# A change to a kernel

A Trainium2 kernel in raw Bass. Each change is traced through the code before it is run; then its result is given, and at the end why.

## The reference

~~~python
import jax, jax.numpy as jnp
from jax import lax
import numpy as np
D_MODEL = 1024
BATCH = 1
SEQ = 1024
DEPTH = 1
PLE_DIM = 256
RWKV_WIDTH = 512
RWKV_HEAD = 64
RWKV_HEADS = RWKV_WIDTH // RWKV_HEAD
DECAY_LORA = 64
AAA_LORA = 64
GATE_LORA = 128
GMLP_WIDTH = D_MODEL - RWKV_WIDTH
GMLP_HEADS = 8
GMLP_HEAD = GMLP_WIDTH // GMLP_HEADS
CHUNK = 128
D_FF = 2816
RMS_EPS = 1e-6
LN_EPS = 1e-5
GN_EPS = 64e-5
RWKV_COLS = 3 * RWKV_WIDTH + DECAY_LORA + AAA_LORA + GATE_LORA
IN_COLS = RWKV_COLS + 2 * GMLP_WIDTH
RWKV_SPLITS = (RWKV_WIDTH, 2 * RWKV_WIDTH, 3 * RWKV_WIDTH,
               3 * RWKV_WIDTH + DECAY_LORA, 3 * RWKV_WIDTH + DECAY_LORA + AAA_LORA)
kernel_name = 'hybrid_rwkv7_chunked_gmlp_macaron_ple'
def rms_norm(x, g):
    xf = x.astype(jnp.float32)
    y = xf * lax.rsqrt(jnp.mean(xf * xf, axis=-1, keepdims=True) + RMS_EPS)
    return (y * g.astype(jnp.float32)).astype(x.dtype)
def layer_norm(x, g, b, eps):
    xf = x.astype(jnp.float32)
    mu = jnp.mean(xf, axis=-1, keepdims=True)
    var = jnp.mean(jnp.square(xf - mu), axis=-1, keepdims=True)
    y = (xf - mu) * lax.rsqrt(var + eps)
    return (y * g.astype(jnp.float32) + b.astype(jnp.float32)).astype(x.dtype)
def swiglu(x, w1, w3, w2):
    return (jax.nn.silu(x @ w1) * (x @ w3)) @ w2
def token_shift(z, mu):
    z_prev = jnp.pad(z[:, :-1], ((0, 0), (1, 0), (0, 0)))
    return z + (z_prev - z) * mu
def rwkv7_recurrence(r, decay, k, v, kk, a):
    B, T, H, N = r.shape
    def step(S, inp):
        r_t, d_t, k_t, v_t, kk_t, a_t = inp
        sa = jnp.einsum('bhvk,bhk->bhv', S, -kk_t)
        S = (S * d_t[:, :, None, :]
             + sa[..., None] * (kk_t * a_t)[:, :, None, :]
             + v_t[..., None] * k_t[:, :, None, :])
        y_t = jnp.einsum('bhvk,bhk->bhv', S, r_t)
        return S, y_t
    xs = (jnp.moveaxis(r, 1, 0), jnp.moveaxis(decay, 1, 0), jnp.moveaxis(k, 1, 0),
          jnp.moveaxis(v, 1, 0), jnp.moveaxis(kk, 1, 0), jnp.moveaxis(a, 1, 0))
    S0 = jnp.zeros((B, H, N, N), jnp.float32)
    _, y = lax.scan(step, S0, xs)
    return jnp.moveaxis(y, 0, 1)
def rwkv7_group(z, mu, w0, w_decay, a0, w_aaa, w_gate, k_k, k_a, r_k, gn_g, gn_b):
    B, T, _ = z.shape
    H, N = RWKV_HEADS, RWKV_HEAD
    z = token_shift(z, mu)
    r, k, v, zw, za, zg = jnp.split(z, RWKV_SPLITS, axis=-1)
    logw = -jax.nn.softplus(-(w0 + jnp.tanh(zw) @ w_decay)) - 0.5
    decay = jnp.exp(-jnp.exp(logw.astype(jnp.float32)))
    a = jax.nn.sigmoid(a0 + za @ w_aaa)
    g = jax.nn.sigmoid(zg) @ w_gate
    kk = (k * k_k).reshape(B, T, H, N).astype(jnp.float32)
    kk = kk / jnp.maximum(jnp.linalg.norm(kk, axis=-1, keepdims=True), 1e-12)
    k = k * (1.0 + (a - 1.0) * k_a)
    hd = lambda t: t.reshape(B, T, H, N).astype(jnp.float32)
    r4, k4, v4, a4, d4 = hd(r), hd(k), hd(v), hd(a), hd(decay)
    y = rwkv7_recurrence(r4, d4, k4, v4, kk, a4)
    y = layer_norm(y, gn_g.reshape(H, N), gn_b.reshape(H, N), GN_EPS)
    y = y + jnp.sum(r4 * k4 * r_k.astype(jnp.float32), axis=-1, keepdims=True) * v4
    return (y.reshape(B, T, RWKV_WIDTH) * g).astype(z.dtype)
def chunked_sgu_group(z, ln_g, ln_b, w_s, b_s):
    B, T, _ = z.shape
    u, v = jnp.split(jax.nn.gelu(z, approximate=False), 2, axis=-1)
    v = layer_norm(v, ln_g, ln_b, LN_EPS)
    v = v.reshape(B, T // CHUNK, CHUNK, GMLP_HEADS, GMLP_HEAD)
    causal = jnp.tril(jnp.ones((CHUNK, CHUNK), dtype=bool))
    ws = jnp.where(causal[None], w_s, jnp.zeros_like(w_s))
    mixed = jnp.einsum('hts,bcshd->bcthd', ws, v) + b_s.T[None, None, :, :, None]
    return u * mixed.reshape(B, T, GMLP_WIDTH)
def setup_inputs(seed: int = 0) -> dict:
    key = jax.random.key(seed)
    ks = jax.random.split(key, 40)
    L, D = DEPTH, D_MODEL
    def nrm(k, shape, scale):
        return jax.random.normal(k, shape, jnp.float32) * scale
    def gain(k, shape):
        return 1.0 + nrm(k, shape, 0.05)
    return {
        'x': nrm(ks[0], (BATCH, SEQ, D), 1.0),
        'p': nrm(ks[1], (DEPTH, BATCH, SEQ, PLE_DIM), 1.0),
        'norm_ffn1': gain(ks[2], (L, D)),
        'ffn1_w1': nrm(ks[3], (L, D, D_FF), D ** -0.5),
        'ffn1_w3': nrm(ks[4], (L, D, D_FF), D ** -0.5),
        'ffn1_w2': nrm(ks[5], (L, D_FF, D), D_FF ** -0.5),
        'norm_mix': gain(ks[6], (L, D)),
        'w_in': nrm(ks[7], (L, D, IN_COLS), D ** -0.5),
        'shift_mu': jax.random.uniform(ks[8], (L, RWKV_COLS), jnp.float32),
        'rwkv_w0': jax.random.uniform(ks[9], (L, RWKV_WIDTH), jnp.float32, -6.5, -1.5),
        'rwkv_w_decay': nrm(ks[10], (L, DECAY_LORA, RWKV_WIDTH), 0.1 * DECAY_LORA ** -0.5),
        'rwkv_a0': nrm(ks[11], (L, RWKV_WIDTH), 0.1),
        'rwkv_w_aaa': nrm(ks[12], (L, AAA_LORA, RWKV_WIDTH), AAA_LORA ** -0.5),
        'rwkv_w_gate': nrm(ks[13], (L, GATE_LORA, RWKV_WIDTH), GATE_LORA ** -0.5),
        'rwkv_k_k': 0.85 + nrm(ks[14], (L, RWKV_WIDTH), 0.05),
        'rwkv_k_a': 1.0 + nrm(ks[15], (L, RWKV_WIDTH), 0.05),
        'rwkv_r_k': nrm(ks[16], (L, RWKV_HEADS, RWKV_HEAD), 0.1),
        'rwkv_gn_g': gain(ks[17], (L, RWKV_WIDTH)),
        'rwkv_gn_b': nrm(ks[18], (L, RWKV_WIDTH), 0.02),
        'sgu_ln_g': gain(ks[19], (L, GMLP_WIDTH)),
        'sgu_ln_b': nrm(ks[20], (L, GMLP_WIDTH), 0.02),
        'sgu_w_s': nrm(ks[21], (L, GMLP_HEADS, CHUNK, CHUNK), 0.5 * CHUNK ** -0.5),
        'sgu_b_s': 1.0 + nrm(ks[22], (L, GMLP_HEADS, CHUNK), 0.1),
        'w_out': nrm(ks[23], (L, D, D), D ** -0.5),
        'norm_ffn2': gain(ks[24], (L, D)),
        'ffn2_w1': nrm(ks[25], (L, D, D_FF), D ** -0.5),
        'ffn2_w3': nrm(ks[26], (L, D, D_FF), D ** -0.5),
        'ffn2_w2': nrm(ks[27], (L, D_FF, D), D_FF ** -0.5),
        'norm_ple': gain(ks[28], (L, D)),
        'w_ple_gate': nrm(ks[29], (L, D, D), D ** -0.5),
        'w_ple': nrm(ks[30], (L, PLE_DIM, D), PLE_DIM ** -0.5),
        'norm_final': gain(ks[31], (D,)),
    }
def reference(x, p, norm_ffn1, ffn1_w1, ffn1_w3, ffn1_w2, norm_mix, w_in, shift_mu,
              rwkv_w0, rwkv_w_decay, rwkv_a0, rwkv_w_aaa, rwkv_w_gate, rwkv_k_k, rwkv_k_a,
              rwkv_r_k, rwkv_gn_g, rwkv_gn_b, sgu_ln_g, sgu_ln_b, sgu_w_s, sgu_b_s, w_out,
              norm_ffn2, ffn2_w1, ffn2_w3, ffn2_w2, norm_ple, w_ple_gate, w_ple, norm_final):
    h = x
    for i in range(DEPTH):
        h = h + 0.5 * swiglu(rms_norm(h, norm_ffn1[i]), ffn1_w1[i], ffn1_w3[i], ffn1_w2[i])
        n = rms_norm(h, norm_mix[i])
        z = n @ w_in[i]
        y_rwkv = rwkv7_group(z[..., :RWKV_COLS], shift_mu[i], rwkv_w0[i], rwkv_w_decay[i],
                             rwkv_a0[i], rwkv_w_aaa[i], rwkv_w_gate[i], rwkv_k_k[i],
                             rwkv_k_a[i], rwkv_r_k[i], rwkv_gn_g[i], rwkv_gn_b[i])
        y_sgu = chunked_sgu_group(z[..., RWKV_COLS:], sgu_ln_g[i], sgu_ln_b[i],
                                  sgu_w_s[i], sgu_b_s[i])
        y = jnp.concatenate([y_rwkv, y_sgu], axis=-1)
        h = h + y @ w_out[i]
        h = h + 0.5 * swiglu(rms_norm(h, norm_ffn2[i]), ffn2_w1[i], ffn2_w3[i], ffn2_w2[i])
        gate = jax.nn.sigmoid(rms_norm(h, norm_ple[i]) @ w_ple_gate[i])
        h = h + gate * (p[i] @ w_ple[i])
    return rms_norm(h, norm_final)
_drawn_inputs = setup_inputs
def setup_inputs(seed=0):
    import zlib
    import numpy as np
    out = dict(_drawn_inputs(seed))
    spreads = {}
    factors = {'rwkv_w_decay': 8.0,
     'rwkv_a0': 4.992,
     'rwkv_k_k': 3.709,
     'rwkv_k_a': 3.522,
     'rwkv_gn_g': 3.786,
     'rwkv_gn_b': 8.0,
     'sgu_ln_g': 8.0,
     'sgu_ln_b': 30.392,
     'norm_ffn2': 3.569,
     'norm_ple': 56.784}
    for name, (base, spread) in spreads.items():
        noise = np.random.default_rng([zlib.crc32(name.encode()), seed]).standard_normal(out[name].shape)
        drawn = base * np.exp(spread * noise) if base else spread * noise
        out[name] = __import__('jax').numpy.asarray(drawn.astype(out[name].dtype))
    for name, factor in factors.items():
        out[name] = (out[name] * factor).astype(out[name].dtype)
    return out
~~~

## The kernel

This version passes the check below. Parts that the changes do not touch are left out, as marked.

~~~python
from contextlib import ExitStack
import numpy as np
import concourse.bass as bass
from concourse import mybir
F32 = mybir.dt.float32
F32R = mybir.dt.float32r
U32 = mybir.dt.uint32
ALU = mybir.AluOpType
ACT = mybir.ActivationFunctionType
AX_X = mybir.AxisListType.X
P = 128
NB = 512
RAW_SLOTS = 3
SPLIT_SLOTS = 6
UNIT = 1024
MIX_CONSTS = 12
class Stage:
    def __init__(self, name, iters, body, first_unit, ring, start, raw_ring, unit=UNIT):
        self.name, self.iters, self.body, self.first = name, iters, body, first_unit
        self.ring, self.start, self.raw_ring, self.unit = ring, start, raw_ring, unit
        self.end = first_unit + iters * body
    def raw_at(self, j):
        if self.raw_ring == RAW_SLOTS:
            return (j % RAW_SLOTS) * self.unit
        return RAW_SLOTS * UNIT - 2 * self.unit + (j % 2) * self.unit
# ... lines 26 to 31 stand in the diff
    T, D = x.shape[1], x.shape[2]
    F = io["ffn1_w1"].shape[2]
    KD = D // P
    HALVES = T // NB
    TT = T // P
    FT = F // P
    PLE = p.shape[3]
    KP = PLE // P
    IN_COLS = io["w_in"].shape[2]
    assert D == UNIT and HALVES == 2 and FT % 2 == 0 and IN_COLS % (2 * P) == 0
    stages, unit = {}, 0
    for name, iters, body, ring, start, raw_ring, width in (
        ("ffn1", FT // 2, 6, SPLIT_SLOTS, 0, RAW_SLOTS, UNIT),
# ... lines 45 to 51 stand in the diff
    G = RWKV_HEADS = io["rwkv_r_k"].shape[1]
    HD = io["rwkv_r_k"].shape[2]
    RW = RWKV_HEADS * HD
# ... lines 55 to 62 left out
    with ExitStack() as ctx:
# ... lines 64 to 67 left out
        hT = sb("hT", [P, KD, T])
# ... lines 69 to 78 left out
        ident = sb("ident", [P, P])
# ... lines 80 to 92 left out
        rms_eps = sb("rms_eps", [P, 1])
        psum = ctx.enter_context(nc.psum_tensor("psum", [P, 8, NB], F32))
# ... lines 95 to 98 left out
        rstd = sb("rstd", [P, TT])
# ... lines 100 to 102 left out
        with ExitStack() as ffn_phase:
            hidH = sb("hidH", [P, 2, T], F32R, ffn_phase)
            hidL = sb("hidL", [P, 2, T], F32R, ffn_phase)
            silu = sb("silu", [P, 2, NB], F32, ffn_phase)
            hid = sb("hid", [P, 2, NB], F32, ffn_phase)
            p_at = nc.sbuf_base
        with ExitStack() as result_phase:
            outs = sb("outs", [P, 4, D], F32, result_phase)
        gain_rows = nc.alloc_sbuf_tensor_at("gain_rows", [P, D], F32, offset=p_at - 2 * NB * 4)
        pTH = nc.alloc_sbuf_tensor_at("pTH", [P, KP, T], F32R, offset=p_at)
# ... lines 113 to 119 stand in the diff
                  [sq_at, sq_at + 8 * NB * 4],
                  [aH_at, aH_at + KD * T * 4],
                  [raw_at, raw_at + UNIT * 4]]
# ... lines 123 to 211 left out
        raw_ready = {n: [sem(f"raw_ready_{n}{i}") for i in range(s.raw_ring)] for n, s in stages.items()}
        high_done = sem("high_done")
        w_split = sem("w_split")
        w_free = sem("w_free")
        const_ready = sem("const_ready")
        made = sem("made")
        x_ready = [sem(f"x_ready{i}") for i in range(TT // 2)]
# ... lines 219 to 223 left out
        tiles = HALVES * KD
        SUMMED_BY_POOL = ("ffn1", "mix", "ple")
        NORM_PER = dict(squared=tiles, summed=tiles, spread=HALVES, rooted=HALVES, inverted=HALVES,
                        high=tiles, ready=tiles)
        norm = {k: sem(f"norm_{k}") for k in NORM_PER}
        tile_squared = sem("tile_squared")
        tile_summed = sem("tile_summed")
        def in_tiles(name, count):
            return {"ffn1": 0, "ffn2": KD, "final": KD + tiles}[name] + count
        def in_norm(name, k, count):
            if k in ("squared", "summed"):
                return max(SUMMED_BY_POOL.index(name) * tiles - KD, 0) + count
            return NORMS.index(name) * NORM_PER[k] + count
        ffn = {}
        for n in ("ffn1", "ffn2"):
            ffn[n] = {k: sem(f"{n}_{k}") for k in
                      ("up", "scaled", "silued", "banks_free", "product", "high", "hid_ready", "down", "added")}
        pT = {k: sem(f"p_{k}") for k in ("loaded", "turned", "high", "ready")}
# ... lines 242 to 247 stand in the diff
            return (1 if m >= 2 else 0) if last else m % 2
        win = {k: sem(f"w_in_{k}") for k in ("done", "copied")}
        z_stored = [sem("z_stored0"), sem("z_stored1")]
# ... lines 251 to 273 left out
        def at(name, c, k=None):
# ... lines 275 to 277 left out
        def columns_of(w, m, k):
            return io[w][0].rearrange("(k p) c -> p k c", p=P)[:, :k, bass.ts(m, P)]
        def rows_of(w, m):
            return io[w][0][bass.ts(m, P), :]
        def store_result(engine, t):
            engine.wait_ge(fin["copied"], 2 * t + 2)
            engine.dma_start(out[0, t * P:(t + 1) * P, :], outs[:, t % 4, :]).then_inc(fin[f"stored{t % 4}"], 16)
        block = ctx.enter_context(nc.Block())
        @block.sync
        def _(sp):
            def tile_source(s, i, j):
                if s.name in io_w:
                    w1, w3, w2 = io_w[s.name]
                    m = i * 2 + (j // 2 if j < 4 else j - 4)
                    if j < 4:
# ... lines 293 to 299 stand in the diff
            def load_chunk(c):
                sp.wait_ge(ev["shifted"], at("shifted", c - 1))
                sp.dma_start(zc[:], z_scratch[0:SHIFTED * P, bass.ds(c * C, C + 1)]
# ... lines 303 to 308 left out
            for s in stages.values():
# ... lines 310 to 315 left out
                with sp.Fori(0, s.iters) as i:
                    for j in range(s.body):
                        u = i * s.body + (s.first + j)
                        sp.wait_ge(w_split, u + (1 + RAW_SLOTS - s.raw_ring))
                        slot = s.raw_at(j)
                        dst = raw[:, slot:slot + UNIT]
                        src = tile_source(s, i, j)
                        if len(src.shape) == 3:
                            dst = dst.rearrange("p (k c) -> p k c", c=P)
                        ready = raw_ready[s.name][j % s.raw_ring]
                        sp.dma_start(dst, src).then_inc(ready, 16)
# ... lines 327 to 334 stand in the diff
        @block.gpsimd
        def _(pool):
            pool.sem_inc(w_split, RAW_SLOTS)
            pool.memset(ident[:], 0.0).then_inc(made, 1)
# ... lines 339 to 342 left out
            pool.memset(rms_eps[:], 1e-6).then_inc(made, 1)
# ... lines 344 to 346 left out
            for k, n in PER.items():
                pool.sem_inc(ev[k], 2 * n)
            NORM_OF = {"ffn1": "ffn1", "w_in": "mix", "gate": "ple"}
            def norm_part(name):
                for h in range(HALVES):
                    for k in range(KD):
# ... lines 353 to 355 left out
                        pool.wait_ge(norm["squared"], in_norm(name, "squared", n + 1))
                        if k == 0:
                            pool.tensor_copy(sums[:, h, :], sq[:, n % 4, :]).then_inc(norm["summed"], 1)
                        else:
                            pool.wait_ge(norm["summed"], in_norm(name, "summed", n))
                            pool.tensor_tensor(sums[:, h, :], sums[:, h, :], sq[:, n % 4, :],
                                               ALU.add).then_inc(norm["summed"], 1)
            def mix_constants():
                pool.wait_ge(ffn["ffn1"]["added"], 4 + stages["ffn1"].iters * 2 * KD)
# ... lines 365 to 442 left out
            def pool_rest(c, par, first, last):
# ... lines 444 to 456 left out
                pool.tensor_tensor(heads(bv[:]), heads(v_nat[:]), head_wide(bonus[:, par, :]),
                                   ALU.mult).then_inc(ev["bv"], 1)
                if not last:
                    pool_front(c + 1)
            for s in stages.values():
# ... lines 462 to 472 left out
                def split_tile(i, j, freed):
                    u = i * s.body + (s.first + j)
                    turns = s.body // s.raw_ring
                    landed = (i * turns + (j // s.raw_ring + 1)) * (16 * per)
                    pool.wait_ge(raw_ready[s.name][j % s.raw_ring], landed)
                    pool.wait_ge(w_free, freed)
                    r, w = s.raw_at(j), s.split_at(j)
                    pool.tensor_tensor(wH[:, w:w + s.unit], raw[:, r:r + s.unit],
                                       zero[:].to_broadcast([P, s.unit]), ALU.add).then_inc(high_done, 1)
                    pool.wait_ge(high_done, u + 1)
                    pool.tensor_tensor(wL[:, w:w + s.unit], raw[:, r:r + s.unit],
                                       wH[:, w:w + s.unit].bitcast(F32),
                                       ALU.subtract).then_inc(w_split, 1)
# ... lines 486 to 499 stand in the diff
                    for j in range(s.body):
                        split_tile(i, j, i * s.body + (s.first + j) + (1 + SPLIT_SLOTS - s.ring))
        @block.tensor
        def _(pe):
            pe.sem_inc(w_free, SPLIT_SLOTS)
            def products(acc, wat, actH, actL, first, last):
                pe.matmul(acc, wH[:, wat:wat + P], actH, start=first, stop=False)
                pe.matmul(acc, wH[:, wat:wat + P], actL, start=False, stop=False)
                return pe.matmul(acc, wL[:, wat:wat + P], actH, start=False, stop=last)
            def half(h):
                return slice(h * NB, (h + 1) * NB)
            def turn_vecs():
                pe.wait_ge(const_ready, 16 * len(VECTORS))
                pe.transpose(psum[:, 0, 0:n_rows], vec_rows[:], ident[0:n_rows, 0:n_rows]).then_inc(vecs_turned, 1)
# ... lines 514 to 524 left out
            def spread_sums(name, h):
                if name == "ffn1" and h == 0:
                    pe.wait_ge(x_used_dve, TT)
                    pe.wait_ge(x_used_act, TT)
# ... lines 529 to 539 left out
            def ready(name, h, k):
                pe.wait_ge(norm["ready"], in_norm(name, "ready", h * KD + k + 1))
            def ffn_products(name, st):
                s = ffn[name]
                pe.sem_inc(s["banks_free"], 2)
                pe.sem_inc(s["added"], 4)
                def group(i, first):
                    for f in range(2):
                        for h in range(HALVES):
                            for w in range(2):
# ... lines 550 to 552 left out
                                bank = 2 * h + w
# ... lines 554 to 572 left out
                    for f in range(2):
                        pe.wait_ge(w_split, i * 6 + (st.first + 4 + f + 1 + RAW_SLOTS))
                    for h in range(HALVES):
                        pe.wait_ge(s["hid_ready"], i * 4 + (3 + h))
                        for d in range(KD):
                            bank = 4 + (h * KD + d) % 4
                            pe.wait_ge(s["added"], i * (2 * KD) + (h * KD + d + 1))
# ... lines 580 to 587 left out
            def turn_p():
                pe.wait_ge(pT["loaded"], 16)
                for t in range(TT):
                    if t >= 2:
                        pe.wait_ge(pT["ready"], t - 1)
                    for k in range(KP):
                        m = pe.transpose(psum[:, 6 + t % 2, k * P:(k + 1) * P],
                                         p_rows[:, t, k * P:(k + 1) * P], ident[:])
# ... lines 596 to 605 stand in the diff
                                ready("ple", h, k)
# ... lines 607 to 643 stand in the diff
                    for j in range(2):
                        pe.wait_ge(w_split, i * 2 + (st.first + j + 1 + RAW_SLOTS))
                        for h in range(HALVES):
                            n = 2 * j + h
                            pe.wait_ge(win["copied"], i * 4 + (n + 1))
                            for k in range(KD):
                                if first and j == 0:
                                    ready("mix", h, k)
                                m = products(psum[:, n, :], st.split_at(j) + k * P, aH[:, k, half(h)],
                                             aL[:, k, half(h)], k == 0, k == KD - 1)
                            m.then_inc(win["done"], 1)
                            if first and j == 0:
                                spread_sums("mix", h)
# ... lines 657 to 661 left out
            def w_out_products(st):
                pe.sem_inc(w_out_added, 4)
                def group(i, first, last):
                    for n, (j, h) in enumerate(items(first or last)):
                        pe.wait_ge(w_split, i * 2 + (st.first + j + 1 + RAW_SLOTS))
                        pe.wait_ge(w_out_added, i * 4 + (n + 1))
                        for k in range(KD):
                            if first and j == 0:
                                pe.wait_ge(y_split, h * KD + k + 1)
                            m = products(psum[:, n, :], st.split_at(j) + k * P, aH[:, k, half(h)],
                                         aL[:, k, half(h)], k == 0, k == KD - 1)
                        m.then_inc(w_out_done, 1)
                        if first and n == 1:
                            pe_turn_y(CHUNKS - 1)
# ... lines 676 to 688 left out
            def cols(h):
                return slice(HD * h, HD * h + HD)
            def head_at(slot):
# ... lines 692 to 699 stand in the diff
                    pe.wait_ge(ev["gram_used"], at("gram_used", c - 1, 9))
                    mm(psum[:, 4, :], tanh_w[0:64, :], w_lora[0:64, :]).then_inc(ev["w_raw"], 1)
                    pe.wait_ge(ev["gram_used"], at("gram_used", c - 1))
# ... lines 703 to 883 left out
            ffn_products("ffn1", stages["ffn1"])
            w_in_products(stages["w_in"])
            pe_mix()
# ... lines 887 to 893 stand in the diff
                return slice(h * NB, (h + 1) * NB)
            def load_x():
                def load_rows(c):
# ... lines 897 to 915 left out
            def high(name, gain, h, k):
                act.activation(aH[:, k, half(h)], hT[:, k, half(h)], ACT.Copy,
                               scale=vecs[:, gain + k:gain + k + 1]).then_inc(norm["high"], 1)
            def square(name, h, k):
                n = h * KD + k
                if n >= 4:
                    act.wait_ge(norm["summed"], in_norm(name, "summed", n - 3))
# ... lines 923 to 929 left out
            def root(name, h):
                act.wait_ge(norm["spread"], in_norm(name, "spread", h + 1))
                act.activation(rs[:, h, :], psum[:, 4 + h, :], ACT.Sqrt, bias=rms_eps[:]).then_inc(norm["rooted"], 1)
            def hidden(name, st):
                s = ffn[name]
                def group(i, first):
                    for f in range(2):
                        for h in range(HALVES):
                            n = 2 * f + h
                            if first and f == 0:
                                root(name, h)
                            act.wait_ge(s["scaled"], i * 4 + (n + 1))
                            act.activation(silu[:, h, :], silu[:, h, :], ACT.Silu).then_inc(s["silued"], 1)
                            act.wait_ge(s["product"], i * 4 + (n + 1))
                            act.activation(hidH[:, f, half(h)], hid[:, h, :], ACT.Copy).then_inc(s["high"], 1)
# ... lines 945 to 947 left out
            def after_adds(name, st):
                base = (st.iters - 1) * 2 * KD + 4
                return lambda h, k: act.wait_ge(ffn[name]["added"], base + h * KD + k + 1)
            def split_p():
                for t in range(TT):
                    act.wait_ge(pT["turned"], t + 1)
                    act.activation(pTH[:, :, t * P:(t + 1) * P],
                                   psum[:, 6 + t % 2, 0:PLE].rearrange("p (k c) -> p k c", c=P),
                                   ACT.Copy).then_inc(pT["high"], 1)
            def gate_sigmoid(st):
# ... lines 958 to 973 stand in the diff
                         (w_lora[0:64, :], io["rwkv_w_decay"][0]), (w_lora[64:128, :], io["rwkv_w_aaa"][0]),
                         (w_gate[:], io["rwkv_w_gate"][0]),
                         (ws_rows[:], io["sgu_w_s"][0].rearrange("h t s -> t h s"))]
                for dst, name in ((w0_rows, "rwkv_w0"), (gn_g, "rwkv_gn_g"), (gn_b, "rwkv_gn_b"),
                                  (ln_g, "sgu_ln_g"), (ln_b, "sgu_ln_b")):
                    loads.append((dst[:], io[name][0:1, :].to_broadcast([P, NB])))
# ... lines 980 to 986 left out
            def store_z(st):
                for j in range(2):
                    act.sem_inc(z_stored[j], 16)
                act.wait_ge(mix_made, 1)
                with act.Fori(0, st.iters) as i:
                    for j in range(2):
                        act.wait_ge(z_stored[j], i * 16 + 16)
                        act.sem_inc(zout_free, 1)
                        act.wait_ge(win["copied"], i * 4 + (4 + 2 * j + 2))
# ... lines 996 to 1004 left out
            def act_front(piece, c, par):
                if piece == 0:
# ... lines 1007 to 1010 left out
                    for k in range(KR):
                        m = act.activation(aT[:, k, :], psum[:, 5, k * P:(k + 1) * P], ACT.Sigmoid,
                                           bias=vecs[:, a0 + k:a0 + k + 1])
# ... lines 1014 to 1020 left out
                if piece == 2:
# ... lines 1022 to 1027 left out
                    def tiles(x):
# ... lines 1029 to 1114 left out
            for h in range(HALVES):
# ... lines 1116 to 1118 left out
                act.wait_ge(x_used_dve, (h + 1) * (TT // 2))
                act.wait_ge(x_used_act, (h + 1) * (TT // 2))
# ... lines 1121 to 1138 left out
            n = 4 * (stages["w_out"].iters - 1) + 4
            for h in range(HALVES):
                highs("ffn2", VECTORS["norm_ffn2"], h,
                      lambda h, k: k == 0 and act.wait_ge(w_out_added, n + 2 * h + 2), squares=False)
            hidden("ffn2", stages["ffn2"])
            st_ffn2 = stages["ffn2"]
# ... lines 1145 to 1157 stand in the diff
                return slice(h * NB, (h + 1) * NB)
            def place_x(h):
                for t in range(h * (TT // 2), (h + 1) * (TT // 2)):
                    dve.wait_ge(x_turned, 2 * t + 1)
                    dve.tensor_copy(hT[:, 0:4, t * P:(t + 1) * P],
                                    psum[:, 4 + 2 * (t % 2), :].rearrange("p (k c) -> p k c", c=P)
                                    ).then_inc(x_used_dve, 1)
            def low(name, h, k):
                gain = VECTORS["norm_" + name] + k
                dve.wait_ge(norm["high"], in_norm(name, "high", h * KD + k + 1))
                dve.scalar_tensor_tensor(out=aL[:, k, half(h)], in0=hT[:, k, half(h)],
                                         scalar=vecs[:, gain:gain + 1], in1=aH[:, k, half(h)].bitcast(F32),
                                         op0=ALU.mult, op1=ALU.subtract).then_inc(norm["ready"], 1)
            def sum_square(name, n, hk, slot, h, first, sq=sq):
                if first:
                    dve.sem_inc(tile_squared, 1)
                    dve.tensor_tensor(sums[:, h, :], hk, hk, ALU.mult).then_inc(tile_summed, 1)
                    return
                dve.tensor_tensor(sq[:, slot, :], hk, hk, ALU.mult).then_inc(tile_squared, 1)
                dve.wait_ge(tile_squared, n + in_tiles(name, 0))
                dve.wait_ge(tile_summed, n + in_tiles(name, -1))
                dve.tensor_tensor(sums[:, h, :], sums[:, h, :], sq[:, slot, :], ALU.add).then_inc(tile_summed, 1)
            def invert(name, h):
                dve.wait_ge(norm["rooted"], in_norm(name, "rooted", h + 1))
                dve.reciprocal(rs[:, h, :], rs[:, h, :]).then_inc(norm["inverted"], 1)
                dve.wait_ge(norm["inverted"], in_norm(name, "inverted", h + 1))
            def hidden_and_adds(name, st, next_norm):
                s = ffn[name]
                def group(i, first, last):
# ... lines 1187 to 1224 left out
            def scale_z(st):
                def group(i, first):
                    for j in range(2):
                        dve.wait_ge(zout_free, i * 2 + (j + 1))
                        for h in range(HALVES):
                            n = 2 * j + h
                            dve.wait_ge(win["done"], i * 4 + (n + 1))
                            if h == 1:
                                dve.sem_inc(w_free, 1)
                            if first and j == 0:
                                invert("mix", h)
                            dve.tensor_tensor(zout[:, j, 1 + h * NB:1 + (h + 1) * NB], psum[:, n, :],
                                              rs[:, h, :], ALU.mult).then_inc(win["copied"], 1)
# ... lines 1238 to 1241 left out
                group(st.iters - 1, False)
            def split_p():
                for t in range(TT):
                    dve.wait_ge(pT["high"], t + 1)
                    dve.tensor_tensor(pTL[:, :, t * P:(t + 1) * P],
# ... lines 1247 to 1289 stand in the diff
                    dve.tensor_tensor(wsT[:, 4 * g:4 * g + 4, :],
                                      psum[:, 4 + g, :].rearrange("p (h c) -> p h c", c=P),
                                      strict_incl[:, C:2 * C].unsqueeze(1).to_broadcast([P, 4, C]),
                                      ALU.mult).then_inc(ws_placed, 1)
            def dve_front(piece, c, par, rwkv=True, sgu=True):
# ... lines 1295 to 1311 left out
                if piece == 2 and sgu:
                    dve.wait_ge(ev["v_rs"], at("v_rs", c))
                    dve.tensor_scalar(vn[:], psum[:, 7, :], v_mv[:, 0:1], v_rs[:], ALU.subtract,
                                      ALU.mult).then_inc(ev["v_norm"], 1)
# ... lines 1316 to 1420 left out
            def add_w_out(st):
# ... lines 1422 to 1426 left out
                def group(i, first, last):
                    for n, (j, h) in enumerate(items(first or last)):
                        dve.wait_ge(w_out_done, i * 4 + (n + 1))
                        if frees(n, first or last):
                            dve.sem_inc(w_free, frees(n, first or last))
                        hk = hT[:, bass.ds(i * 2 + j, 1), half(h)].rearrange("p a c -> p (a c)")
                        dve.tensor_tensor(hk, hk, psum[:, n, :], ALU.add).then_inc(w_out_added, 1)
                        dve.wait_ge(w_out_added, i * 4 + (n + 5))
                        sum_square("ffn2", i * 4 + (n + 1), hk, n, h, first and j == 0)
                        if first and n == 0:
                            y_low(1)
                        if last and n == 1:
                            for k in range(KD):
                                low("ffn2", 0, k)
# ... lines 1441 to 1448 left out
            for h in range(HALVES):
# ... lines 1450 to 1454 left out
                dve.wait_ge(x_used_act, (h + 1) * (TT // 2))
                for k in range(KD):
                    low("ffn1", h, k)
            for k in range(KD):
                sum_square("ffn1", k + 1, hT[:, k, half(1)], k % 2, 1, k == 0, hid)
            hidden_and_adds("ffn1", stages["ffn1"], "mix")
            scale_z(stages["w_in"])
            dve_mix()
# ... lines 1463 to 1469 stand in the diff
        'norm_ffn2', 'ffn2_w1', 'ffn2_w3', 'ffn2_w2', 'norm_ple', 'w_ple_gate', 'w_ple', 'norm_final']
def shape_constants(P=128, levels=6):
    row, col = np.arange(P)[:, None], np.arange(P)[None, :]
    mid = row <= P // 2 - 1
    unit = -np.exp(np.float32(-0.5))
# ... lines 1475 to 1498 left out
~~~

## The check

Each version is built for the chip and then run in the instruction-level simulator with its race detector on. The run must end, and the outputs must be finite and agree with the reference within bounds. A version can fail by a data race, a semaphore race, a deadlock, NaN or inf, wrong values, a read of memory that it has not written, or a refusal by the build. The simulator fills memory that was never written with NaN and refuses most reads of bytes that still belong to an earlier tile.

## Change 1, to the kernel above

~~~diff
--- before.py
+++ after.py
@@ -26,6 +26,8 @@
     def split_at(self, j):
         if self.ring == SPLIT_SLOTS:
             return ((self.start + j) % SPLIT_SLOTS) * self.unit
+        if self.ring == 4:
+            return (self.start * UNIT + j * self.unit) if j < 3 else 0
         return self.start * UNIT + (j % 2) * self.unit
 def build(nc, io, out):
     x, p = io["x"], io["p"]
@@ -45,7 +47,7 @@
         ("w_in", IN_COLS // P // 2, 2, 2, 0, 2, UNIT),
         ("w_out", KD // 2, 2, 2, 0, 2, UNIT),
         ("ffn2", FT // 2, 6, SPLIT_SLOTS, 2, RAW_SLOTS, UNIT),
-        ("gate", KD // 2, 2, 2, 2, 2, UNIT + KP * P),
+        ("gate", KD // 4, 4, 4, 2, 2, UNIT + KP * P),
     ):
         stages[name] = Stage(name, iters, body, unit, ring, start, raw_ring, width)
         unit = stages[name].end
@@ -113,7 +115,6 @@
         pTL = nc.alloc_sbuf_tensor_at("pTL", [P, KP, T], F32R, offset=p_at + KP * T * 4)
         p_rows = nc.alloc_sbuf_tensor_at("p_rows", [P, TT, PLE], F32, offset=hid_at)
         assert HALVES * NB == T
-        KB = 1024
         spaces = [[hid_at, nc.sbuf_usable_end],
                   [wH_at + 2 * UNIT * 4, wH_at + 6 * UNIT * 4],
                   [wL_at + 2 * UNIT * 4, wL_at + 6 * UNIT * 4],
@@ -242,6 +243,9 @@
         gate = {k: sem(f"gate_{k}") for k in ("done", "scaled", "sigmoid", "product", "added")}
         gain_ready = sem("gain_ready")
         fin = {k: sem(f"result_{k}") for k in ("turned", "copied", "stored0", "stored1", "stored2", "stored3")}
+        def gate_items(last):
+            return [(j, h) for h in range(HALVES) for j in range(4)] if last else \
+                   [(j, h) for j in range(4) for h in range(HALVES)]
         def items(last):
             return [(0, 0), (1, 0), (0, 1), (1, 1)] if last else [(0, 0), (0, 1), (1, 0), (1, 1)]
         def frees(m, last):
@@ -293,7 +297,7 @@
                         return columns_of((w1, w3)[j % 2], m, KD)
                     return rows_of(w2, m)
                 return columns_of({"w_in": "w_in", "w_out": "w_out", "gate": "w_ple_gate"}[s.name],
-                                  i * 2 + j, KD)
+                                  i * s.body + j, KD)
             def load_u_and_v(c):
                 sp.dma_start(gc[:], z_scratch[SHIFTED * P:ZT * P, bass.ds(c * C + 1, C)]
                              .rearrange("(k p) c -> p k c", p=P)).then_inc(ev["g_loaded"], 16)
@@ -327,8 +331,8 @@
                         if s.name == "gate":
                             sp.dma_start(
                                 raw[:, slot + UNIT:slot + s.unit].rearrange("p (k c) -> p k c", c=P),
-                                columns_of("w_ple", i * 2 + j, KP)).then_inc(ready, 16)
-            for t in range(0, TT, 2):
+                                columns_of("w_ple", i * s.body + j, KP)).then_inc(ready, 16)
+            for t in range(TT):
                 store_result(sp, t)
             for t in range(4):
                 sp.wait_ge(fin[f"stored{t}"], 16 * (TT // 4))
@@ -486,14 +490,14 @@
                 ahead = 4 if s.name == "ffn2" else 2
                 for j in range(ahead):
                     u = s.first + j
-                    split_tile(0, j, {"w_in": u + 1, "gate": s.first + 3}.get(
+                    split_tile(0, j, {"w_in": u + 1, "gate": s.first + 4}.get(
                         s.name, u + 1 + SPLIT_SLOTS - s.ring))
                 if s.name == "w_out":
                     pool_tail(CHUNKS - 1, 1)
                 if s.name in NORM_OF:
                     norm_part(NORM_OF[s.name])
                 for j in range(ahead, s.body):
-                    split_tile(0, j, s.first + j + 1)
+                    split_tile(0, j, s.first + {2: 4, 3: 6}[j] if s.name == "gate" else s.first + j + 1)
                 if s.name == "w_in":
                     mix_constants()
                 with pool.Fori(1, s.iters) as i:
@@ -596,10 +600,11 @@
                     m.then_inc(pT["turned"], 1)
             def gate_products(st):
                 pe.sem_inc(gate["added"], 2)
-                def group(i, first, last):
-                    for m, (j, h) in enumerate(items(last)):
-                        pe.wait_ge(w_split, i * 2 + (st.first + j + 1 + RAW_SLOTS))
-                        pe.wait_ge(gate["added"], i * 4 + (m + 1))
+                for i in range(st.iters):
+                    first, last = i == 0, i == st.iters - 1
+                    for m, (j, h) in enumerate(gate_items(last)):
+                        pe.wait_ge(w_split, i * 4 + (st.first + j + 1 + RAW_SLOTS))
+                        pe.wait_ge(gate["added"], i * 8 + (m + 1))
                         w = st.split_at(j)
                         for k in range(KD):
                             if first and j == 0:
@@ -607,37 +612,32 @@
                             products(psum[:, 2 * (m % 2), :], w + k * P, aH[:, k, half(h)],
                                      aL[:, k, half(h)], k == 0, k == KD - 1)
                         for k in range(KP):
-                            mm_ = products(psum[:, 2 * (m % 2) + 1, :], w + UNIT + k * P,
-                                           pTH[:, k, half(h)], pTL[:, k, half(h)],
-                                           k == 0, k == KP - 1)
-                        mm_.then_inc(gate["done"], 1)
+                            done = products(psum[:, 2 * (m % 2) + 1, :], w + UNIT + k * P,
+                                            pTH[:, k, half(h)], pTL[:, k, half(h)],
+                                            k == 0, k == KP - 1)
+                        done.then_inc(gate["done"], 1)
                         if first and j == 0:
                             spread_sums("ple", h)
-                        if last and m == 2:
+                        if last and m == 4:
                             result_sums(0)
-                group(0, True, False)
-                with pe.Fori(1, st.iters - 1) as i:
-                    group(i, False, False)
-                group(st.iters - 1, False, True)
+                        if last and m >= 5:
+                            turn_result(m - 5)
             def result_sums(h):
-                pe.wait_ge(tile_summed, in_tiles("final", tiles - (2 if h == 0 else 0)))
+                pe.wait_ge(tile_summed, in_tiles("final", tiles - (4 if h == 0 else 0)))
                 for t in range(TT // 2):
                     m = pe.matmul(psum[:, 4 if h == 0 else 0, t:t + 1], sums[:, h, t * P:(t + 1) * P],
                                   inv_width[:], start=True, stop=True)
                 m.then_inc(norm["spread"], 1)
-            def turn_result():
+            def turn_result(t):
                 pe.wait_ge(norm["rooted"], in_norm("final", "rooted", 1))
-                for t in range(TT):
-                    if t == TT // 2:
-                        result_sums(1)
-                    for q in range(2):
-                        bank = 4 + (2 * t + q) % 4
-                        if t >= 2:
-                            pe.wait_ge(fin["copied"], 2 * t + q - 3)
-                        for k in range(4):
-                            m = pe.transpose(psum[:, bank, k * P:(k + 1) * P],
-                                             hT[:, 4 * q + k, t * P:(t + 1) * P], ident[:])
-                        m.then_inc(fin["turned"], 1)
+                for q in range(2):
+                    bank = 4 + (2 * t + q) % 4
+                    if t >= 2:
+                        pe.wait_ge(fin["copied"], 2 * t + q - 3)
+                    for k in range(4):
+                        m = pe.transpose(psum[:, bank, k * P:(k + 1) * P],
+                                         hT[:, 4 * q + k, t * P:(t + 1) * P], ident[:])
+                    m.then_inc(fin["turned"], 1)
             def w_in_products(st):
                 pe.sem_inc(win["copied"], 4)
                 def group(i, first):
@@ -692,8 +692,6 @@
                 return 2 * (slot % 4) + slot // 4
             def mm(out, lhsT, rhs, start=True, stop=True):
                 return pe.matmul(out, lhsT, rhs, start=start, stop=stop)
-            def bank3(b):
-                return psum[:, b, :].rearrange("p (k c) -> p k c", c=P)
             def pe_front(piece, c, par, rwkv=True, sgu=True):
                 if piece == 0 and rwkv:
                     pe.wait_ge(ev["lora_in"], at("lora_in", c, 1))
@@ -887,7 +885,10 @@
             w_out_products(stages["w_out"])
             ffn_products("ffn2", stages["ffn2"])
             gate_products(stages["gate"])
-            turn_result()
+            turn_result(3)
+            result_sums(1)
+            for t in range(4, TT):
+                turn_result(t)
         @block.scalar
         def _(act):
             def half(h):
@@ -958,16 +959,21 @@
                 act.wait_ge(ffn["ffn2"]["added"], 4 + st_ffn2.iters * 2 * KD)
                 act.dma_start(gain_rows[:], io["norm_final"].unsqueeze(0).to_broadcast([P, D])
                               ).then_inc(gain_ready, 16)
-                def group(i, first):
-                    for m in range(4):
-                        if first and m < 2:
+                for i in range(st.iters):
+                    for m in range(8):
+                        if i == 0 and m < 2:
                             root("ple", m)
-                        act.wait_ge(gate["scaled"], i * 4 + (m + 1))
+                        act.wait_ge(gate["scaled"], i * 8 + (m + 1))
                         act.activation(silu[:, m % 2, :], silu[:, m % 2, :],
                                        ACT.Sigmoid).then_inc(gate["sigmoid"], 1)
-                group(0, True)
-                with act.Fori(1, st.iters) as i:
-                    group(i, False)
+                        if i == st.iters - 1 and m == 4:
+                            root_final(0)
+                root_final(1)
+            def root_final(h):
+                act.wait_ge(norm["spread"], in_norm("final", "spread", h + 1))
+                c = h * (TT // 2)
+                act.activation(rstd[:, c:c + TT // 2], psum[:, 4 if h == 0 else 0, 0:TT // 2], ACT.Sqrt,
+                               bias=rms_eps[:]).then_inc(norm["rooted"], 1)
             def load_mix_consts():
                 act.wait_ge(ffn["ffn1"]["added"], 4 + stages["ffn1"].iters * 2 * KD)
                 loads = [(shape_masks[:], io["masks"]),
@@ -1145,13 +1151,6 @@
             for h in range(HALVES):
                 highs("ple", VECTORS["norm_ple"], h, after_adds("ffn2", st_ffn2))
             gate_sigmoid(stages["gate"])
-            for h in range(HALVES):
-                act.wait_ge(norm["spread"], in_norm("final", "spread", h + 1))
-                c = h * (TT // 2)
-                act.activation(rstd[:, c:c + TT // 2], psum[:, 4 if h == 0 else 0, 0:TT // 2], ACT.Sqrt,
-                               bias=rms_eps[:]).then_inc(norm["rooted"], 1)
-            for t in range(1, TT, 2):
-                store_result(act, t)
         @block.vector
         def _(dve):
             def half(h):
@@ -1247,43 +1246,42 @@
                                       psum[:, 6 + t % 2, 0:PLE].rearrange("p (k c) -> p k c", c=P),
                                       pTH[:, :, t * P:(t + 1) * P].bitcast(F32), ALU.subtract).then_inc(pT["ready"], 1)
             def gate_adds(st):
-                def group(i, first, last):
-                    for m, (j, h) in enumerate(items(last)):
+                for i in range(st.iters):
+                    first, last = i == 0, i == st.iters - 1
+                    for m, (j, h) in enumerate(gate_items(last)):
                         s = silu[:, m % 2, :]
-                        dve.wait_ge(gate["done"], i * 4 + (m + 1))
-                        if frees(m, last):
-                            dve.sem_inc(w_free, frees(m, last))
+                        dve.wait_ge(gate["done"], i * 8 + (m + 1))
+                        if first and h == 1:
+                            dve.sem_inc(w_free, 1)
                         if first and j == 0:
                             invert("ple", h)
                         dve.tensor_tensor(s, psum[:, 2 * (m % 2), :], rs[:, h, :],
                                           ALU.mult).then_inc(gate["scaled"], 1)
-                        dve.wait_ge(gate["sigmoid"], i * 4 + (m + 1))
+                        dve.wait_ge(gate["sigmoid"], i * 8 + (m + 1))
                         dve.tensor_tensor(s, s, psum[:, 2 * (m % 2) + 1, :], ALU.mult).then_inc(gate["product"], 1)
-                        dve.wait_ge(gate["product"], i * 4 + (m + 1))
-                        hk = hT[:, bass.ds(i * 2 + j, 1), half(h)].rearrange("p a c -> p (a c)")
+                        dve.wait_ge(gate["product"], i * 8 + (m + 1))
+                        hk = hT[:, i * 4 + j, half(h)]
                         dve.tensor_tensor(hk, hk, s, ALU.add).then_inc(gate["added"], 1)
-                        dve.wait_ge(gate["added"], i * 4 + (m + 3))
-                        sum_square("final", i * 4 + (m + 1), hk, m, h, first and j == 0)
-                group(0, True, False)
-                with dve.Fori(1, st.iters - 1) as i:
-                    group(i, False, False)
-                group(st.iters - 1, False, True)
-            def scale_result():
-                dve.wait_ge(gain_ready, 16)
-                for t in range(TT):
-                    if t % (TT // 2) == 0:
-                        n = 1 + t // (TT // 2)
-                        dve.wait_ge(norm["rooted"], in_norm("final", "rooted", n))
-                        dve.reciprocal(rstd[:, t:t + TT // 2], rstd[:, t:t + TT // 2]).then_inc(norm["inverted"], 1)
-                        dve.wait_ge(norm["inverted"], in_norm("final", "inverted", n))
-                    if t >= 4:
-                        dve.wait_ge(fin[f"stored{t % 4}"], 16 * (t // 4))
-                    for q in range(2):
-                        dve.wait_ge(fin["turned"], 2 * t + q + 1)
-                        dve.scalar_tensor_tensor(out=outs[:, t % 4, q * NB:(q + 1) * NB],
-                                                 in0=psum[:, 4 + (2 * t + q) % 4, :], scalar=rstd[:, t:t + 1],
-                                                 in1=gain_rows[:, q * NB:(q + 1) * NB],
-                                                 op0=ALU.mult, op1=ALU.mult).then_inc(fin["copied"], 1)
+                        dve.wait_ge(gate["added"], i * 8 + (m + 3))
+                        sum_square("final", i * 8 + (m + 1), hk, m % 4, h, first and j == 0)
+                        if last and m >= 5:
+                            scale_result(m - 5)
+            def scale_result(t):
+                if t == 0:
+                    dve.wait_ge(gain_ready, 16)
+                if t % (TT // 2) == 0:
+                    n = 1 + t // (TT // 2)
+                    dve.wait_ge(norm["rooted"], in_norm("final", "rooted", n))
+                    dve.reciprocal(rstd[:, t:t + TT // 2], rstd[:, t:t + TT // 2]).then_inc(norm["inverted"], 1)
+                    dve.wait_ge(norm["inverted"], in_norm("final", "inverted", n))
+                if t >= 4:
+                    dve.wait_ge(fin[f"stored{t % 4}"], 16 * (t // 4))
+                for q in range(2):
+                    dve.wait_ge(fin["turned"], 2 * t + q + 1)
+                    dve.scalar_tensor_tensor(out=outs[:, t % 4, q * NB:(q + 1) * NB],
+                                             in0=psum[:, 4 + (2 * t + q) % 4, :], scalar=rstd[:, t:t + 1],
+                                             in1=gain_rows[:, q * NB:(q + 1) * NB],
+                                             op0=ALU.mult, op1=ALU.mult).then_inc(fin["copied"], 1)
             def place_spatial():
                 for g in range(2):
                     dve.wait_ge(ws_turned, g + 1)
@@ -1463,7 +1461,8 @@
             add_w_out(stages["w_out"])
             hidden_and_adds("ffn2", stages["ffn2"], "ple")
             gate_adds(stages["gate"])
-            scale_result()
+            for t in range(3, TT):
+                scale_result(t)
 _INS = ['x', 'p', 'norm_ffn1', 'ffn1_w1', 'ffn1_w3', 'ffn1_w2', 'norm_mix', 'w_in', 'shift_mu',
         'rwkv_w0', 'rwkv_w_decay', 'rwkv_a0', 'rwkv_w_aaa', 'rwkv_w_gate', 'rwkv_k_k', 'rwkv_k_a',
         'rwkv_r_k', 'rwkv_gn_g', 'rwkv_gn_b', 'sgu_ln_g', 'sgu_ln_b', 'sgu_w_s', 'sgu_b_s', 'w_out',
~~~

### Trace

1. The diff in order.
- `split_at`: new `ring == 4` branch, wH/wL slots.
- Stage table: gate becomes 2 iterations of body 4, ring 4, start 2, raw_ring 2, unit 1024+256=1280.
- `KB` removed; `gate_items` added.
- sync: source index `i * s.body + j`; sync stores every t.
- gpsimd: first-trip `freed` counts 4 (j=0,1), then 4 and 6.
- tensor: gate unrolled, 8 groups per trip, `result_sums(0)` and `turn_result(0..2)` inside the last trip; `bank3` removed.
- scalar: sigmoid unrolled, `root_final` inside; the scalar stores removed.
- vector: unrolled adds, square slot `m % 4`, `w_free` only in the first trip, `scale_result(0..2)` inside.

2. Slots. Columns of wH/wL hold 6*1024 = 6144 words. Gate j=0: 2048..3328; j=1: 3328..4608; j=2: 4608..5888; j=3: 0..1280. All are disjoint and inside 6144. `raw_at` uses 3072-2560 = 512 and 1792, ending at 3072; it fits.

3. Raw counts. `turns = s.body // s.raw_ring` = 2, `landed = (i*2 + j//2 + 1)*16*per`. For j=2, i=0 this is 32*per on slot 0, matching that slot's second fill; i=1, j=3 gives 64*per. The sync wait is `u + (1 + 3 - 2)` = u+2; with `w_split` preset to 3 it means split u-2 is done, the previous user of the same raw slot. Closed.

4. What `w_free` counts do the splits need? Its preset is 6, so a value v means v-6 frees; a normal split asks u+1+6-ring. For ffn2, ring 6, split u asks u+1, meaning unit u-6 is free. Let G = s.first of gate. All ffn2 units freed gives 6+G. Gate j=0,1 ask G+4, so G-2 units are free: all but the last two of ffn2. The ffn2 start is 2, so its last units j=0..5 lie in slots 2,3,4,5,0,1. Gate j=0 needs slots 2 and 3 (units G-6, G-5), j=1 slots 3 and 4 (to G-4): G-2 frees cover units up to G-3. j=2 covers 4608..5888, slots 4 and 5 (G-4, G-3); its ask `s.first + 4` is enough. j=3 covers 0..1280, slots 0 and 1 (G-2, G-1), and asks G+6, all ffn2 freed. Closed, the old G+3 being enough for slots 2 to 4.

5. Trip 2. The pool loop asks `i*4 + (G+j) + (1+6-4)` = G+4+j+3 = G+7+j for i=1: one gate free for j=0, four for j=3. The vector engine increments `if first and h == 1`: in the first trip the order is (0,0),(0,1),(1,0),(1,1)..., so h==1 occurs four times, each after `gate["done"]` for that j's second half. The frees total 6+G+4 = G+10, and the last ask is G+10. Closed. `Fori(1, 2)` runs once. The first-trip count may be tested by pool ordering: `norm_part("ple")` lies between j=1 and j=2. Does norm_part wait on anything that needs tile j=2? It waits `norm["squared"]`, which the scalar engine produces in `highs` before `gate_sigmoid`. The first matmul groups need only tiles 0 and 1; no cycle.

6. PE wait on splits: `i*4 + first + j + 1 + 3` against preset 3: unit split done. In the last trip with order h-major, m=0..3 need j=0..3 for h=0; the splits of trip 2 depend only on trip-1 frees. No cycle.

7. PSUM banks 0..3 by `m % 2`. The PE wait `added >= i*8+m+1`, preset 2: m index n needs n-1 adds, so item n-2 is done. The same bank pair is free. `done` waits i*8+m+1 are exact. Vector `added` wait i*8+m+3 means its own add, with preset 2. `scaled`, `sigmoid`, `product` count 16 overall; consistent.

8. `spread_sums("ple", h)` runs at m=0 and 1 in trip 0 into bank 4+h by `root`'s read `psum[:, 4 + h, :]`. Pending readers of those banks before the result: root("ple", m) reads 4 and 5 early, before scaled. `result_sums(0)` writes bank 4 at last m=4. By then `added` >= 8+5 has been met, so the chain sigmoid after root has completed. Closed.

9. `result_sums(0)` waits `tile_summed >= in_tiles("final", tiles - 4)` = KD+tiles+12, with tiles 16. The vector's `sum_square` order in the last trip is h=0 for m=0..3, so items 1..8 of trip 0 plus 4 of trip 1 are 12 items. All h=0 sums: trip 0 gives four, trip 1 four; complete at item 12. `first and j == 0` uses two plain sums. Exactly 12. The PE reaches it after the m=4 group, while the vector proceeds to item 12 needing only done m=3. No deadlock. Then h=1 sums go to a different slice of `sums`, not read by it.

10. `sum_square` waits: `tile_squared >= n + in_tiles(name,0)`; the first two items sem_inc `tile_squared`. Square slot `m % 4`: the reuse of slot m after four items; vector waits `tile_summed >= n + in_tiles - 1`, so before item n's add the previous add is done. The write to slot for item n occurs before that wait, but item n-1's wait already ensured item n-2's add finished; slot reuse is n-4. Trip 0 m=7 slot 3, trip 1 m=0 slot 0: last used by m=4. Closed. Are slots 0..3 real? `sq[:, n % 4, :]` is used by pool. Pool's ple reads of sq against vector's first square write (item 3, slot 2): the vector passed `invert("ple", 1)` for item 2, which follows spread and hence pool sums. Closed.

11. `turn_result(0)` at last m=5: the wait `rooted >= in_norm("final","rooted",1)`; scalar issues `root_final(0)` after the sigmoid of m=4. The scalar's m=4 needs scaled m=4, whose product is issued earlier by PE. root_final(0) needs spread, posted after the m=4 group. The vector needs sigmoid m=4, issued before root. No cycle. Transposes write bank 4 and 5 for t=0; bank 4 is the source of root_final(0), whose `rooted` has completed. Bank 5 was last read by root("ple",1). t=1 uses 6 and 7, earlier used by `turn_p`; `ready` of pT was posted by the vector's split_p before? The split_p call lies in unseen lines, but the PE's gate groups read pTL and earlier lines must order them; vector runs it before adds or the queue order would differ. Item completion orders it.

12. The critical read: `turn_result(t)` reads all `hT[:, 4*q+k, t*P:(t+1)*P]`, columns t<4, all k, which are h=0. Those adds are finished at the 12-item wait of `result_sums(0)`: each square is after the `added` wait. h=1 adds write columns 512 and up. No overlap. Remaining t=3 also is h=0.

13. Order m=5..7: PE does group m=5, turn_result(0), group 6, turn_result(1), group 7, turn_result(2). turn_result(2) waits `copied >= 1` and 2 (t=2: 4+q-3). The vector's scale_result(0) follows its m=5, so needs turned 2, gained after PE's m=5. PE's group m=7 waits `added` for item 5, fine. Vector m=6 needs done 6, after turn_result(0). PE m=7 waits vector m=5. Scalar: sigmoid 5 after root_final(0). No cycle. t=3 then waits `copied` 3 and 4: scale_result(1), after vector m=6. Then `result_sums(1)` waits tiles all summed, KD+tiles+16, reached at vector m=7, before scale_result(2). Vector's scale_result(2) needs turned 6. Fine.

14. `result_sums(1)` writes bank 0 columns 0..3. Bank 0 last holds m=6's gate product, read before added; item 8 is after. Clean. `root_final(1)` reads bank 0. Scalar runs it after the loop. turn_result(4..) waits only `rooted` 1, but reads h=1 columns; `result_sums(1)`'s PE wait covers the adds. Banks 4..7 are guarded by `copied`: t=4,q=0 waits 5, the previous user of bank 4 being copy 5 (t=2). Right. Vector waits rooted n=2 at t=4 before reciprocal of columns 4..7.

15. The vector's scale_result(0) reciprocal writes rstd 0..3 while root_final(1) writes 4..7. Disjoint. `norm["inverted"]` waits hold counts.

16. Is `gain_rows` or `outs` overlapping something live earlier now? `outs` is allocated in `result_phase` over the FFN-phase region (hidH, hidL, silu, hid). Scale_result(0..2) now writes `outs` while gate still uses `silu` and `sum_square` uses sq. hidH starts at hid_at and is 2*1024*4 = 8 KiB; hidL 8 KiB; silu 2*512*4 = 4 KiB at offset 16 KiB; hid 4 KiB at 20 KiB. outs is 4*1024*4 = 16 KiB at offset 0, ending exactly where silu begins if `sb` starts at the same base. `gain_rows` at p_at - 4 KiB is hid's region. No overlap. `p_rows` at hid_at is 8*256*4 = 8 KiB, read by turn_p's transposes, whose chain to the vector is through pT. `outs` slot 0 and 1 overlay p_rows; turn_p is complete long before (`turned` → `ready` → PE products). Closed.

17. `sq` default in the vector's `sum_square` is `sq`, the four-slot buffer at `sq_at`; the gate call passes no other. Gain load waits `added` of ffn2 fully, and hid is dead then. Is hid's reader, the ffn2 hidden path, done? All down products are before the adds. Closed.

18. Stores. sync alone issues t=0..7 in order; `store_result` waits `copied >= 2t+2`, writes `stored{t%4}`. The vector waits `stored{t%4} >= 16*(t//4)` at t=4: first store on that slot. Final sync waits 16*(8//4)=32 each. One semaphore per slot, the second store issued after the vector consumed the first. Closed.

19. Removed names: `KB`, `bank3` may be used in omitted lines; the printed lines show none. `items(last)` and `frees` remain for w_out. `root_final` is defined after gate_sigmoid inside the same engine function, before the call; resolved at run. `hT[:, i*4+j, half(h)]` is 2-D, legal. `half` in that scope exists. w_split end count: total units 8 as before, so nothing later changes.

20. Stationary reads for j=3: `w + UNIT + k*P` = 0+1024.. to 1280, inside the split. ACT table functions are unchanged; Sqrt between Sigmoids only switches sets. The Trainium skill says such a function missing from the set is handled by a load placed before it.

21. Forecast: the riskiest new access is the transpose of `hT` and the writes of `outs` while the gate still runs; `result_sums(0)`'s wait for 12 items and the 16 KiB extent of `outs` ending at `silu` close it. No fault is found in printed lines; the remaining doubt rests in the omitted lines on `pT` ordering and name use.

Verdict before the run: it passes the check (chance of passing: 86 in 100).

### Result

The version passed the check.

## Why change 1 passed

A near version gave wrong values:

~~~text
output 0 (1, 1024, 1024): relative error 1.392e-01 (under 2e-2 is asked for); farthest at (0, 898, 635): 0.5280784368515015 for -0.8181280493736267
~~~

From that version to this one:

~~~diff
--- before.py
+++ after.py
@@ -298,5 +298,5 @@
                     return rows_of(w2, m)
                 return columns_of({"w_in": "w_in", "w_out": "w_out", "gate": "w_ple_gate"}[s.name],
-                                  i * 2 + j, KD)
+                                  i * s.body + j, KD)
             def load_u_and_v(c):
                 sp.dma_start(gc[:], z_scratch[SHIFTED * P:ZT * P, bass.ds(c * C + 1, C)]
@@ -332,5 +332,5 @@
                             sp.dma_start(
                                 raw[:, slot + UNIT:slot + s.unit].rearrange("p (k c) -> p k c", c=P),
-                                columns_of("w_ple", i * 2 + j, KP)).then_inc(ready, 16)
+                                columns_of("w_ple", i * s.body + j, KP)).then_inc(ready, 16)
             for t in range(TT):
                 store_result(sp, t)
@@ -693,6 +693,4 @@
             def mm(out, lhsT, rhs, start=True, stop=True):
                 return pe.matmul(out, lhsT, rhs, start=start, stop=stop)
-            def bank3(b):
-                return psum[:, b, :].rearrange("p (k c) -> p k c", c=P)
             def pe_front(piece, c, par, rwkv=True, sgu=True):
                 if piece == 0 and rwkv:
~~~

The new body of 4 changes the map from trip and position to column tile. The vector engine adds group (j, h) of trip i into `hT[:, i * 4 + j, half(h)]`, so the weights loaded for that unit must be column tile i*4+j of both `w_ple_gate` and `w_ple`. In `tile_source` and in the second gate load, `i * s.body + j` gives tiles 0..3 in trip 0 and 4..7 in trip 1.

The near version kept `i * 2 + j` in both loads. Trip 0 is still right, but trip 1 loads tiles 2..5 and adds their products into hT tiles 4..7. Every load is in bounds, every semaphore count is unchanged and every value is finite, so only the comparison can object. Its message fits: the farthest element is column 635 = 4*128 + 123, in tile 4, which received the products of tile 2. The final RMS norm then carries part of the error to the other columns of a row. The deciding rule comes from the code: load index and accumulate index must name the same tile. The removed `bank3` is inert in this comparison: no printed line uses it, and the version without it was built and passed.

The early result is held by `result_sums(0)`, which waits for KD + tiles + 12 = 36 sums; items 1 to 12 contain all eight h=0 tiles.

On a chip. No chip run of this version is shown, and a pass in the simulator leaves that open.

The trace in hindsight. The outcome was right, and steps 9, 12, 13 and 16 decide it for the early result: 12 items, columns 0..511 only, no wait cycle, and `outs` ending at 16 KiB where `silu` begins. Their numbers recount correctly.

One place was left untested: step 1 lists "source index `i * s.body + j`", but no later step runs it against `hT[:, i * 4 + j, half(h)]`, and that is where the near version failed.

Step 11 rested on left-out lines and a guess ("Item completion orders it") for the order of `split_p` before banks 6 and 7 are reused. Step 19 rested on left-out lines for `KB` and `bank3`. The pass settles both for the checker.

To carry over. When a loop's trip count and body size change, evaluate each index built from trip and position in the last trip, for every load and for the accumulate that consumes it, and require the same tile; semaphore counts do not reveal a mismatch.
